# Hand-over of the low-part weight split from the query tiles to the expert-table tiles on the Vector engine

A Trainium2 kernel in raw Bass, reviewed for correctness before it was run.

## The reference

~~~python
import math
import jax, jax.numpy as jnp
from jax import lax
import numpy as np
D_MODEL = 1024
BATCH = 1
SEQ = 512
DEPTH = 2
HEAD_DIM = 64
N_Q_HEADS = 16
N_KV_HEADS = 4
Q_PER_KV = N_Q_HEADS // N_KV_HEADS
WINDOW = 128
BLOCK = 128
ROPE_THETA = 10000.0
ATTN_Q_W = N_Q_HEADS * HEAD_DIM
ATTN_KV_W = N_KV_HEADS * HEAD_DIM
CONV_DIM = D_MODEL
CONV_WIDTH = 31
IN_COLS = ATTN_Q_W + 2 * ATTN_KV_W + 2 * CONV_DIM + 2 * D_MODEL
N_KEYS = 128
N_EXPERTS = N_KEYS * N_KEYS
N_RET_HEADS = 8
D_KEY = 256
HALF_KEY = D_KEY // 2
TOPK_HALF = 16
TOPK = 16
PEER_CHUNK = 128
EPS = 1e-6
NEG_INF = -1e30
kernel_name = "hybrid_swa_conformer_peer_adaln"
def rms_norm(x, g):
    xf = x.astype(jnp.float32)
    y = xf * lax.rsqrt(jnp.mean(xf * xf, axis=-1, keepdims=True) + EPS)
    return (y * g.astype(jnp.float32)).astype(x.dtype)
def layer_norm(x, g, b):
    xf = x.astype(jnp.float32)
    mu = jnp.mean(xf, axis=-1, keepdims=True)
    var = jnp.mean(jnp.square(xf - mu), axis=-1, keepdims=True)
    y = (xf - mu) * lax.rsqrt(var + EPS)
    return (y * g.astype(jnp.float32) + b.astype(jnp.float32)).astype(x.dtype)
def rope_tables(positions):
    inv = ROPE_THETA ** (-jnp.arange(0, HEAD_DIM, 2, dtype=jnp.float32) / HEAD_DIM)
    ang = positions.astype(jnp.float32)[..., None] * inv
    return jnp.cos(ang)[:, :, None, :], jnp.sin(ang)[:, :, None, :]
def apply_rope(t, cos, sin):
    t1, t2 = jnp.split(t.astype(jnp.float32), 2, axis=-1)
    return jnp.concatenate([t1 * cos - t2 * sin, t2 * cos + t1 * sin], axis=-1).astype(t.dtype)
def sliding_window_attention(q, k, v, sinks):
    B, S = q.shape[0], q.shape[1]
    nb = S // BLOCK
    qb = q.reshape(B, nb, BLOCK, N_KV_HEADS, Q_PER_KV, HEAD_DIM)
    def band(t):
        tb = t.reshape(B, nb, BLOCK, N_KV_HEADS, HEAD_DIM)
        prev = jnp.concatenate([jnp.zeros_like(tb[:, :1]), tb[:, :-1]], axis=1)
        return jnp.concatenate([prev, tb], axis=2)
    kb, vb = band(k), band(v)
    s = jnp.einsum('bnqgrd,bnkgd->bngrqk', qb, kb).astype(jnp.float32) * (HEAD_DIM ** -0.5)
    qi = jnp.arange(BLOCK)[:, None]
    kj = jnp.arange(2 * BLOCK)[None, :]
    diff = qi + BLOCK - kj
    in_window = (diff >= 0) & (diff < WINDOW)
    key_abs = jnp.arange(nb)[:, None, None] * BLOCK + kj[None] - BLOCK
    mask = in_window[None] & (key_abs >= 0)
    s = jnp.where(mask[None, :, None, None], s, NEG_INF)
    sink = sinks.astype(jnp.float32).reshape(N_KV_HEADS, Q_PER_KV)[None, None, :, :, None, None]
    m = jnp.maximum(jnp.max(s, axis=-1, keepdims=True), sink)
    p = jnp.exp(s - m)
    p = p / (jnp.sum(p, axis=-1, keepdims=True) + jnp.exp(sink - m))
    o = jnp.einsum('bngrqk,bnkgd->bnqgrd', p.astype(vb.dtype), vb)
    return o.reshape(B, S, N_Q_HEADS * HEAD_DIM)
def causal_depthwise_conv(u, w, b):
    y = lax.conv_general_dilated(u, w[:, None, :].astype(u.dtype), window_strides=(1,),
                                 padding=[(CONV_WIDTH - 1, 0)],
                                 dimension_numbers=('NWC', 'WIO', 'NWC'),
                                 feature_group_count=u.shape[-1])
    return y + b.astype(u.dtype)
def hybrid_mixer(h, cos, sin, w_in, q_norm_g, k_norm_g, sinks, w_o_attn,
                 conv_w, conv_b, conv_ln_g, conv_ln_b, w_o_conv, w_out):
    B, S, _ = h.shape
    z = h @ w_in
    cuts = [ATTN_Q_W, ATTN_Q_W + ATTN_KV_W, ATTN_Q_W + 2 * ATTN_KV_W,
            ATTN_Q_W + 2 * ATTN_KV_W + 2 * CONV_DIM]
    q, k, v, glu, gates = jnp.split(z, cuts, axis=-1)
    q = apply_rope(rms_norm(q.reshape(B, S, N_Q_HEADS, HEAD_DIM), q_norm_g), cos, sin)
    k = apply_rope(rms_norm(k.reshape(B, S, N_KV_HEADS, HEAD_DIM), k_norm_g), cos, sin)
    v = v.reshape(B, S, N_KV_HEADS, HEAD_DIM)
    attn = sliding_window_attention(q, k, v, sinks) @ w_o_attn
    ga, gb = jnp.split(glu, 2, axis=-1)
    u = ga * jax.nn.sigmoid(gb)
    u = causal_depthwise_conv(u, conv_w, conv_b)
    u = jax.nn.silu(layer_norm(u, conv_ln_g, conv_ln_b))
    conv = u @ w_o_conv
    g_attn, g_conv = jnp.split(gates, 2, axis=-1)
    merged = jax.nn.sigmoid(g_attn) * attn + jax.nn.sigmoid(g_conv) * conv
    return merged @ w_out
def peer(h, w_query, sub_keys, u_tab, v_tab):
    B, S, D = h.shape
    T = B * S
    xt = h.reshape(T, D)
    q = (xt @ w_query).reshape(T, N_RET_HEADS, 2, HALF_KEY)
    s = jnp.einsum('thpd,hpnd->thpn', q, sub_keys).astype(jnp.float32)
    s_half, i_half = lax.top_k(s, TOPK_HALF)
    cand_s = (s_half[:, :, 0, :, None] + s_half[:, :, 1, None, :]).reshape(T, N_RET_HEADS, TOPK_HALF * TOPK_HALF)
    cand_i = (i_half[:, :, 0, :, None] * N_KEYS + i_half[:, :, 1, None, :]).reshape(T, N_RET_HEADS, TOPK_HALF * TOPK_HALF)
    top_s, pos = lax.top_k(cand_s, TOPK)
    ids = jnp.take_along_axis(cand_i, pos, axis=-1)
    gates = jax.nn.softmax(top_s, axis=-1)
    def chunk(args):
        xc, idc, gc = args
        a = jax.nn.gelu(jnp.einsum('chkd,cd->chk', u_tab[idc], xc).astype(jnp.float32), approximate=False)
        coef = (gc * a).astype(xc.dtype)
        return jnp.einsum('chk,chkd->cd', coef, v_tab[idc])
    nc = T // PEER_CHUNK
    y = lax.map(chunk, (xt.reshape(nc, PEER_CHUNK, D),
                        ids.reshape(nc, PEER_CHUNK, N_RET_HEADS, TOPK),
                        gates.reshape(nc, PEER_CHUNK, N_RET_HEADS, TOPK)))
    return y.reshape(B, S, D)
def setup_inputs(seed: int = 0) -> dict:
    key = jax.random.key(seed)
    ks = jax.random.split(key, 24)
    f32 = jnp.float32
    D = D_MODEL
    def nrm(k, shape, scale):
        return jax.random.normal(k, shape, f32) * scale
    x = jax.random.normal(ks[0], (BATCH, SEQ, D), f32)
    c = jax.random.normal(ks[1], (BATCH, D), f32)
    offset = jax.random.randint(ks[2], (BATCH, 1), 0, 1024, dtype=jnp.int32)
    positions = (jnp.arange(SEQ, dtype=jnp.int32)[None, :] + offset).astype(jnp.int32)
    return {
        "x": x,
        "c": c,
        "positions": positions,
        "ada_w": nrm(ks[3], (DEPTH, D, 6 * D), 0.5 * D ** -0.5),
        "ada_b": nrm(ks[4], (DEPTH, 6 * D), 0.01),
        "norm_mix_g": 1.0 + nrm(ks[5], (DEPTH, D), 0.05),
        "w_in": nrm(ks[6], (DEPTH, D, IN_COLS), D ** -0.5),
        "q_norm_g": 1.0 + nrm(ks[7], (DEPTH, HEAD_DIM), 0.05),
        "k_norm_g": 1.0 + nrm(ks[8], (DEPTH, HEAD_DIM), 0.05),
        "attn_sinks": nrm(ks[9], (DEPTH, N_Q_HEADS), 0.5),
        "w_o_attn": nrm(ks[10], (DEPTH, ATTN_Q_W, D), ATTN_Q_W ** -0.5),
        "conv_w": nrm(ks[11], (DEPTH, CONV_WIDTH, CONV_DIM), CONV_WIDTH ** -0.5),
        "conv_b": nrm(ks[12], (DEPTH, CONV_DIM), 0.01),
        "conv_ln_g": 1.0 + nrm(ks[13], (DEPTH, CONV_DIM), 0.05),
        "conv_ln_b": nrm(ks[14], (DEPTH, CONV_DIM), 0.01),
        "w_o_conv": nrm(ks[15], (DEPTH, CONV_DIM, D), CONV_DIM ** -0.5),
        "w_out": nrm(ks[16], (DEPTH, D, D), D ** -0.5),
        "norm_ffn_g": 1.0 + nrm(ks[17], (DEPTH, D), 0.05),
        "peer_w_query": nrm(ks[18], (DEPTH, D, N_RET_HEADS * D_KEY), D ** -0.5),
        "peer_sub_keys": nrm(ks[19], (DEPTH, N_RET_HEADS, 2, N_KEYS, HALF_KEY), HALF_KEY ** -0.5),
        "peer_u": nrm(ks[20], (DEPTH, N_EXPERTS, D), D ** -0.5),
        "peer_v": nrm(ks[21], (DEPTH, N_EXPERTS, D), 0.5),
    }
def reference(x, c, positions, ada_w, ada_b, norm_mix_g, w_in, q_norm_g, k_norm_g, attn_sinks,
              w_o_attn, conv_w, conv_b, conv_ln_g, conv_ln_b, w_o_conv, w_out, norm_ffn_g,
              peer_w_query, peer_sub_keys, peer_u, peer_v):
    cos, sin = rope_tables(positions)
    c_act = jax.nn.silu(c)
    for l in range(DEPTH):
        mod = c_act @ ada_w[l] + ada_b[l]
        sh1, sc1, g1, sh2, sc2, g2 = [m[:, None, :] for m in jnp.split(mod, 6, axis=-1)]
        h = rms_norm(x, norm_mix_g[l]) * (1.0 + sc1) + sh1
        x = x + g1 * hybrid_mixer(h, cos, sin, w_in[l], q_norm_g[l], k_norm_g[l], attn_sinks[l],
                                  w_o_attn[l], conv_w[l], conv_b[l], conv_ln_g[l], conv_ln_b[l],
                                  w_o_conv[l], w_out[l])
        h = rms_norm(x, norm_ffn_g[l]) * (1.0 + sc2) + sh2
        x = x + g2 * peer(h, peer_w_query[l], peer_sub_keys[l], peer_u[l], peer_v[l])
    return x
_drawn_inputs = setup_inputs
def setup_inputs(seed=0):
    import zlib
    import numpy as np
    out = dict(_drawn_inputs(seed))
    spreads = {}
    factors = {'ada_b': 3.225,
     'norm_mix_g': 3.809,
     'q_norm_g': 8.0,
     'k_norm_g': 8.0,
     'attn_sinks': 8.0,
     'conv_b': 8.0,
     'conv_ln_g': 3.986,
     'conv_ln_b': 8.0}
    for name, (base, spread) in spreads.items():
        noise = np.random.default_rng([zlib.crc32(name.encode()), seed]).standard_normal(out[name].shape)
        drawn = base * np.exp(spread * noise) if base else spread * noise
        out[name] = __import__('jax').numpy.asarray(drawn.astype(out[name].dtype))
    for name, factor in factors.items():
        out[name] = (out[name] * factor).astype(out[name].dtype)
    return out
~~~

## The kernel before

This version passed the check below.

Parts that the change does not touch are left out, as marked.

~~~python
from contextlib import ExitStack
import numpy as np
import concourse.bass as bass
from concourse import mybir
F32 = mybir.dt.float32
F32R = mybir.dt.float32r
F16 = mybir.dt.float16
U32 = mybir.dt.uint32
I32 = mybir.dt.int32
ALU = mybir.AluOpType
ACT = mybir.ActivationFunctionType
AX = mybir.AxisListType.X
P = 128
DEPTH, D, T = 2, 1024, 512
C = D // P
HEAD, NKV, R = 64, 4, 4
NB = T // P
TAPS = 31
PAD = TAPS - 1
NKEYS = 128
RH, TOPK = 8, 16
EPS = 1e-6
LOWEST = -3.0e38
EARLY = 2
FIRST_GATES = 4
ND = T - P
NBD = NB - 1
GROUP = 8
GROUPS = ND // GROUP
U_ROUTE = 28
U_POOL = 2
LOW_EVERY = 3000
C_FIRST, C_TILES = 33, 85
HALF = 64
HALF_GROUPS = HALF // GROUP
STORED = ND // HALF - 2
NS = STORED * HALF
PARTS = 16
STORE_TILES = 12
PART = NKEYS // PARTS
EXP_TILE = 27
SLOTS = 4
ADA_ALL = 6 * C
ADA_1 = 2 * C
ADA_2 = 6 * C
LN_STEPS = 2 * C
PAIRS = ((0, 3, TOPK), (3, TOPK, 4))
CAND = sum((a1 - a0) * b for a0, a1, b in PAIRS)
ROW4 = PAIRS[1][0] * TOPK // 4 - PAIRS[1][0]
DOTS_FIRST, DOTS_BY_GROUP = 4, 114
GATE_UP = 32768.0
TOP_STEPS = RH * 45 + NB * 64 + 5
I_K, I_V, I_Q = 2 * EARLY, 2 * EARLY + 2, 2 * EARLY + 4
I_GLU = I_Q + C - 2 * EARLY
I_AG = 28
I_AO = I_AG + FIRST_GATES
I_AP = I_AO + FIRST_GATES
I_CG = 44
I_CP = I_CG + 2 * FIRST_GATES
I_OUT = 60
I_QRY = 68
I_U = 84
I_W = I_U + NKEYS
NT = I_W + NKEYS
NE = I_W
O_GN = 0
O_CW = O_GN + 2 * C
O_CB = O_CW + C * TAPS
O_LG = O_CB + C
O_LB = O_LG + C
O_QG = O_LB + C
O_KG = O_QG + 1
O_SK = O_KG + 1
O_AB = O_SK + NKV * R
O_UB = O_AB + 6 * C
O_VB = O_UB + 1
PL = O_VB + 1
UNITS = NB * NKV
EARLY_TAPS = (0, 0, 0, 0, 5, 4, 3, 2, 2, 2, 2, 3, 3, 3, 3, 3)
UNIT_TAPS = (7, 7, 7, 6) + (8,) * (UNITS - 4)
GATE_TAPS = 7
ADDED = {5: (1, 2, 3, 4), 6: (5,)}
MIDDLE_LOADS = {54: (0, 1), 56: (2, 3), 58: (4, 5, 6), 60: (7, 8, 9, 10), 62: (11, 12, 13, 14),
                64: (15, 16, 17, 18), 66: (19, 20, 21, 22), 67: (23,), 69: (24, 25, 26), 71: (27,),
                76: (28,), 78: (29,), 80: (30,), 82: (31,)}
MIDDLE_USES = {53: (0, 1, 2), 55: (3, 4, 5, 6), 57: (7, 8, 9, 10), 59: (11, 12, 13, 14),
               60: (15, 16), 61: (17, 18), 62: (19, 20), 63: (21, 22), 64: (23,),
               70: (24,), 72: (25,), 74: (26,), 76: (27,), 78: (28,), 80: (29,), 82: (30,), 84: (31,)}
def gate_tile(c):
    return 2 * c if c < EARLY else I_GLU + 2 * c
def unit(u):
    p, n, pair = u // (2 * NB), u // 2 % NB, u % 2
    return n, p, pair
def own(n):
    return P if n == 0 else 0
def dots_by(g):
    sides, between = min(g, HALF_GROUPS) + max(0, g - (STORED + 1) * HALF_GROUPS), min(max(0, g - HALF_GROUPS), STORED * HALF_GROUPS)
    whole = 28 * HALF_GROUPS * 2 + 22 * STORED * HALF_GROUPS
    return DOTS_FIRST + (28 * sides + 22 * between) * DOTS_BY_GROUP // whole
def group_tile(g):
    return C_FIRST + g * C_TILES // GROUPS
def product_tile(g):
    return group_tile(g) + 1
K_ID, K_MEAN, K_BLK, K_PERM, K_IOTA, K_MASK, K_INV, K_EPS, K_EPSK, K_EPSQ = 0, 128, 256, 384, 512, 640, 896, 897, 898, 899
NCON = 900
MAGIC = 12582912.0
PI = float(np.float32(3.1415925))
TP1 = 6.28125
TP2 = float(np.float32(0.00193500518798828125))
TP3 = float(2 * np.pi - TP1 - TP2)
def constants():
    k = np.arange(P)
    con = np.zeros((P, NCON), np.float32)
    con[:, K_ID:K_ID + P] = np.eye(P)
    con[:, K_MEAN:K_MEAN + P] = 1.0 / D
    con[:, K_BLK:K_BLK + P] = (k[:, None] // HEAD == k[None] // HEAD)
    half = HEAD // 2
    con[:, K_IOTA:K_IOTA + P] = k[None]
    diff = k[:, None] + P - np.arange(2 * P)[None]
    seen = (diff >= 0) & (diff < P)
    con[:, K_MASK:K_MASK + 2 * P] = np.where(seen, 0.0, -1e30)
    inv = np.float32(10000.0) ** (-np.arange(0, HEAD, 2, dtype=np.float32) / np.float32(HEAD))
    con[:, K_INV] = np.where(k % HEAD < half, -1.0, 1.0) * inv[k % half]
    con[:, K_EPS] = EPS / D ** 2
    con[:, K_EPSK] = EPS
    con[:, K_EPSQ] = EPS * HEAD
    return con
def build_trunk(nc, stream, u_rows, ada, params_d, keys_d, con_d, x_d, c_d, pos_d, c_scr, g_scr, out_d):
    with ExitStack() as ctx:
        region_base = [nc.sbuf_base]
        def at(name, off_kb, shape, dt=F32):
            return nc.alloc_sbuf_tensor_at(name, shape, dt, offset=off_kb)
        def sem(name):
            return ctx.enter_context(nc.semaphore(name))
        cur = [-(-region_base[0] // 64) * 64]
        def keep(name, shape, dt=F32):
            n = 4
            for d in shape[1:]:
                n *= d
            n = n * mybir.dt.size(dt) // 4
            t = at(name, cur[0], shape, dt)
            cur[0] += -(-n // 64) * 64
            return t
        xT = keep("xT", [P, C, T])
        h_hi_base = cur[0]
        h_hi = keep("h_hi", [P, C, T], F32R)
        h_lo_base = cur[0]
        h_lo = keep("h_lo", [P, C, T], F32R)
        raw_base = cur[0]
        raw = keep("raw", [P, 4, C, P])
        w_lo = at("w_lo", raw_base, [P, 4, C, P], F32R)
        w_hi = keep("w_hi", [P, 4, C, P], F32R)
        con = keep("con", [P, NCON])
        params = keep("params", [P, DEPTH, PL])
        lp = keep("lp", [P, PL])
        cact = keep("cact", [P, D])
        mv = keep("mv", [P, 3 * C])
        md = keep("md", [P, 6 * C])
        gs = keep("gs", [P, 2, C])
        macc = keep("macc", [P, 4])
        spare = keep("spare", [P, 32])
        st = keep("st", [P, 2, 6, R])
        rs = keep("rs", [P, 2 * NB])
        rq = keep("rq", [P, 2, 2 * NB * R])
        cosT = keep("cosT", [P, T])
        sinT = keep("sinT", [P, T])
        cur[0] += 960
        rstd_base = cur[0]
        rstd = keep("rstd", [P, T])
        sq_base = cur[0]
        sq = keep("sq", [P, 2, T])
# ... lines 172 to 178 left out
        KB = 1024
# ... lines 180 to 204 left out
        qk = at("qk", base + 16 * KB, [P, 4, T])
        v16 = at("v16", base + 24 * KB, [P, NB, 2 * RH, TOPK])
        i16 = at("i16", base + 28 * KB, [P, NB, 2 * RH, TOPK], U32)
        eq = at("eq", base + 32 * KB, [P, 2, RH, TOPK, TOPK], F16)
        cand = at("cand", base + 40 * KB, [P, RH, CAND])
        small = base + 48 * KB
        i16h = at("i16h", small, [P, 2, RH, TOPK], F16)
        places = at("places", small + 512, [P, TOPK], F16)
        ab_two = at("ab_two", base + 44 * KB, [P, 2, RH * TOPK, 2], F16)
        t16 = at("t16", base + 45 * KB, [P, NB, RH, TOPK])
        p16 = at("p16", small + 1536, [P, RH, TOPK], U32)
        shifted = at("shifted", small + 2048, [P, 3, RH * TOPK], U32)
        parts = at("parts", small + 3584, [P, 3, RH * TOPK])
        abf = at("abf", small + 5120, [P, 2, RH * TOPK])
        line4 = at("line4", small + 6144, [P, RH * TOPK])
        esum = at("esum", base + 47 * KB, [P, 2, NB, RH])
        row_no = at("row_no", small + 6784, [P, 2, P])
        routed = at("routed", small + 8192, [P, NB, 3, RH * TOPK])
        ij = at("ij", base + 64 * KB, [P, 2, ND], F16)
        gate_hi = at("gate_hi", base + 64 * KB + 1536, [P, ND], F16)
# ... lines 225 to 231 left out
        stage = at("stage", base, [P, 2, NKEYS, HALF])
        keys = at("keys", base + 74 * KB, [P, 2 * RH, NKEYS])
        one_i = at("one_i", base + 74 * KB, [P, 2, GROUP // 2, P, 2], F16)
        one_j = at("one_j", base + 78 * KB, [P, 2, GROUP // 2, P, 2], F16)
# ... lines 236 to 248 left out
        ps = ctx.enter_context(nc.psum_tensor("ps", [P, 8, 512], F32))
# ... lines 250 to 365 left out
        def _(sp):
# ... lines 367 to 379 left out
            with sp.Fori(0, DEPTH) as l:
# ... lines 381 to 411 left out
                with sp.Fori(20 // 4, 52 // 4) as r:
                    for s in range(4):
                        load(s, l * NT + 4 * r + s)
                for i in range(52, I_U):
                    load(i % 4, l * NT + i)
                    for k in MIDDLE_LOADS.get(i, ()):
                        load_middle(k)
                with sp.Fori(I_U // 4, (I_U + U_ROUTE) // 4 + 1) as r:
                    for s in range(4):
                        load(s, l * NT + 4 * r + s)
# ... lines 422 to 427 left out
                for u in range(U_ROUTE + 4, NKEYS + 4):
                    load(u % 4, l * NT + I_U + u)
                    for hb in range(STORED):
                        at = u - 4 - product_tile((hb + 1) * HALF_GROUPS - 1) - 1
# ... lines 432 to 488 left out
        def _(pe):
# ... lines 490 to 499 left out
            with pe.Fori(0, DEPTH) as l:
# ... lines 501 to 674 left out
                half_scores(0)
                for i in range(I_QRY + 2, I_U):
                    proj(i, h_hi, h_lo)
                    half_scores(i - 1 - I_QRY)
                half_scores(I_U - 1 - I_QRY)
                pe.wait_ge(id_r, 1)
                for c in range(C):
# ... lines 682 to 685 left out
                def u_tiles(u0, n):
                    with pe.Fori(0, n // 4) as r:
                        for s in range(4):
                            product(s, l * NT + I_U + u0 + 4 * r + s,
                                    l * (NE // 2) + (I_U + u0) // 2 + 2 * r + s // 2 + 1, h_hi, h_lo, t0=P)
                def u_tile(u):
                    product(u % 4, l * NT + I_U + u, l * (NE // 2) + (I_U + u) // 2 + 1, h_hi, h_lo, t0=P)
                def c_group(g):
                    pe.wait_ge(lr_done, l * GROUPS + g + 1)
# ... lines 695 to 717 left out
                W_ORDER = tuple(range(2, C)) + (0, 1)
# ... lines 719 to 754 left out
        def _(act):
# ... lines 756 to 774 left out
            with act.Fori(0, DEPTH) as l:
# ... lines 776 to 962 left out
                def half_scores_in(hp):
# ... lines 964 to 966 left out
                    nc.scalar.copy(S_ring[:, hp % 8], ps[:, 2 + hp % 4].rearrange("t (b n) -> t b n", b=NB)).then_inc(r_ev, 1)
                for i in range(I_QRY, I_U):
                    high_at(i + 2)
                    act.wait_ge(tile_done, l * NT + i + 5)
                    nc.scalar.copy(qk[:, i % 4], ps[:, i % 2]).then_inc(bank_read[i % 2], 1)
                    if i > I_QRY:
                        half_scores_in(i - 1 - I_QRY)
                half_scores_in(I_U - 1 - I_QRY)
                act.wait_ge(h_tr, l + 1)
                for k in range(2):
                    nc.scalar.copy(h_tok[:, 4 * k:4 * k + 4, 0:P],
                                   ps[:, 6 + k].rearrange("t (c d) -> t c d", c=4)).then_inc(h_ev, 1)
                def u_tile(u):
                    high_at(I_U + u + 2)
                    b = u % 2
                    act.wait_ge(g_st[b], (l * (NKEYS // 2) + u // 2) * 16 + 16)
                    act.wait_ge(tile_done, l * NT + I_U + u + 5)
                    nc.scalar.activation(g_out[:, b], ps[:, b, 0:ND], ACT.Gelu).then_inc(bank_read[b], 1)
                    act.wait_ge(bank_read[b], read_no(I_U + u))
                    act.dma_start(g_scr[u], g_out[:, b]).then_inc(g_st[b], 16)
                def coef_high(s, r):
# ... lines 988 to 1038 left out
        def _(dve):
# ... lines 1040 to 1108 left out
            with dve.Fori(0, DEPTH) as l:
                def w_low(i):
                    dve.wait_ge(hi_done, l * NT + i + 1)
                    nc.vector.tensor_tensor(w_lo[:, i % 4], raw[:, i % 4], w_hi[:, i % 4].bitcast(F32),
# ... lines 1113 to 1226 left out
                for i in range(I_Q + C):
                    w_low(i + 2)
                    if i < I_K and i % 2 == 1:
                        gated(i // 2)
# ... lines 1231 to 1245 left out
                for u in range(UNITS):
# ... lines 1247 to 1254 left out
                    if u + 2 < UNITS:
                        masked(u + 2)
                    w_low(I_Q + C + u + 2)
                    taps(UNIT_TAPS[u] - UNIT_TAPS[u] // 2)
                    if u == 2 * (C - EARLY):
# ... lines 1260 to 1264 left out
                for i in range(I_AO, I_CG):
                    taps(GATE_TAPS)
                    w_low(i + 2)
                    if i < I_AP:
                        m = i - I_AO
                        dve.wait_ge(bank_read[m % 2], read_no(I_AG + m))
                        attn_gated(m, i, agate[:, m])
                    elif i % 2 == 1:
                        m = FIRST_GATES + (i - I_AP) // 2
                        dve.wait_ge(bank_read[0], read_no(i - 1))
                        attn_gated(m, i, sg[:, m % 2])
                w_low(I_CG + 2)
                taps(C * TAPS)
                dve.wait_ge(ln_mm, l * (C + 5) + C)
                for c in range(C):
                    nc.vector.tensor_tensor(yT[:, c], yT[:, c], ps[:, 7], ALU.subtract).then_inc(ln_step, 1)
                    if c == 2:
                        w_low(I_CG + 3)
                w_low(I_CG + 4)
                dve.wait_ge(ln_sq, l * C + 6)
                nc.vector.tensor_tensor(x_squares[:, 4], x_squares[:, 4], x_squares[:, 5], ALU.add).then_inc(ln_sum, 1)
                dve.wait_ge(ln_sq, l * C + C)
                nc.vector.tensor_tensor(x_squares[:, 6], x_squares[:, 6], x_squares[:, 7], ALU.add).then_inc(ln_sum, 1)
                dve.wait_ge(ln_sum, 3 * l + 2)
                nc.vector.tensor_tensor(x_squares[:, 4], x_squares[:, 4], x_squares[:, 6], ALU.add).then_inc(ln_sum, 1)
                w_low(I_CG + 5)
                dve.wait_ge(ln_root, l + 1)
                nc.vector.reciprocal(rstd[:], rstd[:]).then_inc(ln_inv, 1)
                dve.wait_ge(ln_inv, l + 1)
                def conv_low(c):
                    dve.wait_ge(ln_hi, l * C + c + 1)
                    nc.vector.tensor_tensor(n_lo[:, c], hs[:, c % 2], n_hi[:, c].bitcast(F32),
                                            ALU.subtract).then_inc(ln_lo, 1)
                for c in range(C):
                    if c >= 2:
                        dve.wait_ge(ln_silu, l * C + c - 1)
                    nc.vector.tensor_tensor(hx[:, c % 2], yT[:, c], rstd[:], ALU.mult).then_inc(ln_step, 1)
                    if c >= 1:
                        conv_low(c - 1)
                conv_low(C - 1)
                for m in range(C):
                    if m < FIRST_GATES:
                        i = I_CG + FIRST_GATES + m
                        w_low(i + 2)
                        dve.wait_ge(tile_done, l * NT + i + 5)
                        dve.wait_ge(bank_read[m % 2], read_no(I_CG + m))
                        if m >= 2:
                            dve.wait_ge(late_gate, 2 * l + m - 1)
                        b, gate = m % 2, cgate[:, m]
                    else:
                        i = I_CG + 2 * m + 1
                        w_low(i + 1)
                        w_low(i + 2)
                        dve.wait_ge(bank_read[0], read_no(i - 1))
                        dve.wait_ge(tile_done, l * NT + i + 5)
                        b, gate = 1, sg[:, m % 2]
                    if m < 2:
                        dve.wait_ge(ln_silu, (l + 1) * C)
                    nc.vector.tensor_tensor(hx[:, m % 2], ps[:, b], gate, ALU.mult).then_inc(bank_read[b], 1)
                    dve.wait_ge(bank_read[b], read_no(i))
                    nc.vector.tensor_tensor(hx[:, m % 2], hx[:, m % 2], qT[:, m], ALU.add).then_inc(mrg, 1)
                    middle_rows(i) if m < C - 1 else None
                    dve.wait_ge(mrg_hi, l * C + m + 1)
                    nc.vector.tensor_tensor(o_lo[:, m], hx[:, m % 2], o_hi[:, m].bitcast(F32),
                                            ALU.subtract).then_inc(mrg_lo, 1)
                middle_rows(I_OUT - 1)
                dve.wait_ge(mod_step, l * ADA_ALL + ADA_1 + C + 1)
                nc.vector.tensor_tensor(md[:, 2 * C:3 * C], md[:, 2 * C:3 * C], lp[:, O_AB + 2 * C:O_AB + 3 * C],
                                        ALU.add).then_inc(mod_sum, 1)
                dve.wait_ge(mod_sum, 4 * l + 2)
                def add_square(c):
                    dve.wait_ge(sq_done, l * C + c + 1)
                    if c >= 2:
                        dve.wait_ge(sq_added, l * (C - 2) + c - 1)
                    nc.vector.tensor_tensor(x_squares[:, 0], x_squares[:, 0], x_squares[:, c], ALU.add).then_inc(sq_added, 1)
                for c in range(C):
                    i = I_OUT + c
                    if c == C - 1:
                        add_square(C - 2)
                    if i + 2 < I_QRY:
                        w_low(i + 2)
                    dve.wait_ge(tile_done, l * NT + i + 5)
                    nc.vector.scalar_tensor_tensor(out=xT[:, c], in0=ps[:, c % 2], scalar=md[:, 2 * C + c:2 * C + c + 1],
                                                   in1=xT[:, c], op0=ALU.mult, op1=ALU.add).then_inc(bank_read[c % 2], 1)
                    middle_rows(i)
                    for k in ADDED.get(c, ()):
                        add_square(k)
                    if i == I_OUT + 4:
                        dve.wait_ge(mod_step, l * ADA_ALL + 5 * C + 1)
                        nc.vector.tensor_tensor(md[:, 3 * C:5 * C], md[:, 3 * C:5 * C], lp[:, O_AB + 3 * C:O_AB + 5 * C],
                                                ALU.add).then_inc(mod_sum, 1)
                        dve.wait_ge(mod_sum, 4 * l + 3)
                        nc.vector.scalar_tensor_tensor(out=gs[:, 1], in0=md[:, 4 * C:5 * C], scalar=1.0, in1=lp[:, C:2 * C],
                                                       op0=ALU.add, op1=ALU.mult).then_inc(lay, 1)
                w_low(I_QRY)
                w_low(I_QRY + 1)
                norm(1)
                count = [0]
                dots = [0]
                lows = [U_POOL]
                spent = [LOW_EVERY]
                def u_low():
                    u = lows[0]
                    lows[0] += 1
                    dve.wait_ge(hi_done, l * NT + I_U + u + 1)
                    nc.vector.tensor_tensor(w_lo[:, u % 4], raw[:, u % 4], w_hi[:, u % 4].bitcast(F32),
                                            ALU.subtract).then_inc(lo_done, 1)
                def mark(ins, ns=0):
                    count[0] += 1
                    ins.then_inc(top_step, 1)
                    spent[0] += ns
                    if ns and spent[0] >= LOW_EVERY:
                        spent[0] -= LOW_EVERY
                        u_low()
                def settle():
                    dve.wait_ge(top_step, l * TOP_STEPS + count[0])
                def guard():
                    mark(nc.vector.memset(spare[:, 0:1], 0.0))
                def dot():
                    n, k = dots[0], dots[0] % SLOTS
                    dots[0] += 1
                    dve.wait_ge(row_in[k], (l * (2 * P // SLOTS) + n // SLOTS + 1) * 16)
                    row = gbuf[:, k].rearrange("t (c d) -> t c d", c=C)
                    nc.vector.tensor_tensor_reduce(out=row, in0=row, in1=h_tok[:, :, 0:P], scale=1.0, scalar=0.0,
                                                   op0=ALU.mult, op1=ALU.add,
                                                   accum_out=a_sp[:, n:n + 1]).then_inc(row_used, 1)
                def top16(segments, ns=0):
                    def found(r8):
                        for vals, ids, src in segments:
                            mark(nc.vector.max(vals[:, 8 * r8:8 * r8 + 8], src), ns)
                        settle()
                        guard()
                        for vals, ids, src in segments:
                            mark(nc.vector.max_index(ids[:, 8 * r8:8 * r8 + 8], vals[:, 8 * r8:8 * r8 + 8], src), ns)
                    found(0)
                    settle()
                    guard()
                    for vals, ids, src in segments:
                        mark(nc.vector.match_replace(src, vals[:, 0:8], src, LOWEST), ns)
                    settle()
                    guard()
                    found(1)
                in_pairs = numbers[:].rearrange("k (o n) b -> k o n b", o=1)
                for b in range(RH):
                    w_low(I_QRY + 2 * b + 2)
                    w_low(I_QRY + 2 * b + 3)
                    dve.wait_ge(r_ev, l * 16 + 2 * b + 2)
                    guard()
                    top16([(v16[:, tt, hp], i16[:, tt, hp], S_ring[:, hp % 8, tt])
                           for hp in (2 * b, 2 * b + 1) for tt in range(NB)])
                    settle()
                    nc.vector.memset(spare[:, 21 + b:22 + b], 0.0).then_inc(s_read, 1)
                    middle_rows(I_QRY + 2 * b + 2)
                dve.wait_ge(mod_step, l * ADA_ALL + ADA_ALL + 1)
                nc.vector.tensor_tensor(md[:, 5 * C:6 * C], md[:, 5 * C:6 * C], lp[:, O_AB + 5 * C:O_AB + 6 * C],
                                        ALU.add).then_inc(mod_sum, 1)
                dve.wait_ge(lo_done, l * NT + I_U + U_POOL + 4)
                nc.vector.memset(spare[:, 0:1], 0.0)
                for tt in range(NB):
                    v4 = v16[:, tt].rearrange("t (h p) k -> t h p k", p=2)
                    c0 = 0
                    for a0, a1, nb in PAIRS:
                        n = (a1 - a0) * nb
                        mark(nc.vector.tensor_tensor(
                            cand[:, :, c0:c0 + n].rearrange("t h (a b) -> t h a b", b=nb),
                            v4[:, :, 0, a0:a1].rearrange("t h (k o) -> t h k o", o=1).broadcast_to([P, RH, a1 - a0, nb]),
                            v4[:, :, 1, 0:nb].rearrange("t h (o k) -> t h o k", o=1).broadcast_to([P, RH, a1 - a0, nb]),
                            ALU.add), 500)
                        c0 += n
                    mark(nc.vector.tensor_copy(i16h[:].rearrange("t p h k -> t h p k"),
                                               i16[:, tt].rearrange("t (h p) k -> t h p k", p=2)), 350)
                    mark(nc.vector.tensor_copy(places[:], iota[:, 0:TOPK]), 100)
                    settle()
                    guard()
                    top16([(t16[:, tt, h], p16[:, h], cand[:, h]) for h in range(RH)], 210)
                    settle()
                    pos = p16[:].rearrange("t h k -> t (h k)")
                    mark(nc.vector.tensor_scalar(shifted[:, 0], pos, 4, None, ALU.logical_shift_right), 200)
                    mark(nc.vector.tensor_scalar(shifted[:, 1], pos, 2, None, ALU.logical_shift_right), 200)
                    mark(nc.vector.tensor_copy(parts[:, 2], pos), 250)
                    settle()
                    if tt == NB - 1:
                        mark(nc.vector.tensor_copy(esum[:, 0].rearrange("t b (h o) -> t (b h) o", o=1),
                                                   t16[:].rearrange("t b h k -> t (b h) k")[:, :, 0:1]))
                        settle()
                        nc.vector.tensor_tensor(t16[:].rearrange("t b h k -> t (b h) k"), t16[:].rearrange("t b h k -> t (b h) k"),
                                                esum[:, 0].rearrange("t b (h o) -> t (b h) o", o=1)
                                                .broadcast_to([P, NB * RH, TOPK]), ALU.subtract).then_inc(g_exp, 1)
                    mark(nc.vector.tensor_copy(parts[:, 0:2], shifted[:, 0:2]), 350)
                    settle()
                    mark(nc.vector.scalar_tensor_tensor(out=abf[:, 0], in0=parts[:, 1], scalar=float(ROW4), in1=parts[:, 0],
                                                        op0=ALU.subtract, op1=ALU.max), 300)
                    settle()
                    mark(nc.vector.tensor_scalar(line4[:], abf[:, 0], 4.0, float(4 * ROW4), ALU.mult, ALU.add), 300)
                    settle()
                    mark(nc.vector.scalar_tensor_tensor(out=line4[:], in0=abf[:, 0], scalar=float(TOPK), in1=line4[:],
                                                        op0=ALU.mult, op1=ALU.min), 300)
                    settle()
                    mark(nc.vector.tensor_tensor(abf[:, 1], parts[:, 2], line4[:], ALU.subtract), 300)
                    settle()
                    mark(nc.vector.tensor_copy(ab_two[:], abf[:].rearrange("t p (k o) -> t p k o", o=1)
                                               .broadcast_to([P, 2, RH * TOPK, 2])), 600)
                    settle()
                    n = 2 * RH * TOPK
                    mark(nc.vector.tensor_tensor(
                        eq[:].rearrange("t p h k (a b) -> t (p h k) a b", b=2),
                        ab_two[:].rearrange("t p k (o b) -> t (p k) o b", o=1).broadcast_to([P, n, TOPK // 2, 2]),
                        places[:].rearrange("t (o a b) -> t o a b", o=1, b=2).broadcast_to([P, n, TOPK // 2, 2]),
                        ALU.is_equal), 2250)
                    settle()
                    e3 = eq[:].rearrange("t p h k a -> t (p h) k a")
                    mark(nc.vector.tensor_tensor(
                        e3, e3, i16h[:].rearrange("t p h (o a) -> t (p h) o a", o=1).broadcast_to([P, 2 * RH, TOPK, TOPK]),
                        ALU.mult), 2250)
                    settle()
                    e2 = eq[:].rearrange("t p h k a -> t (p h k) a")
                    for half in (8, 4, 2):
                        mark(nc.vector.tensor_tensor(e2[:, :, 0:half], e2[:, :, 0:half], e2[:, :, half:2 * half], ALU.add), 150 * half)
                        settle()
                    mark(nc.vector.tensor_tensor(routed[:, tt, 0:2].rearrange("t p (k o) -> t (p k) o", o=1),
                                                 e2[:, :, 0:1], e2[:, :, 1:2], ALU.add), 400)
                    settle()
                    if tt == 0:
                        mark(nc.vector.scalar_tensor_tensor(out=row_no[:, 0], in0=routed[:, 0, 0], scalar=float(NKEYS),
                                                            in1=routed[:, 0, 1], op0=ALU.mult, op1=ALU.add))
                        mark(nc.vector.scalar_tensor_tensor(out=row_no[:, 1], in0=routed[:, 0, 1], scalar=float(P),
                                                            in1=routed[:, 0, 0], op0=ALU.mult, op1=ALU.add))
                        settle()
                        nc.vector.tensor_scalar(ids_v[:], row_no[:, 1], lp[:, O_VB:O_VB + 1], None, ALU.add)
                        nc.vector.tensor_scalar(ids_u[:], row_no[:, 0], lp[:, O_UB:O_UB + 1], None,
                                                ALU.add).then_inc(ids_in, 1)
                dve.wait_ge(g_exp, 2 * l + 2)
                mark(nc.vector.tensor_reduce(esum[:, 1].rearrange("t b h -> t (b h)"), t16[:].rearrange("t b h k -> t (b h) k"),
                                             AX, ALU.add))
                settle()
                mark(nc.vector.reciprocal(esum[:, 0], esum[:, 1]))
                settle()
                for t0, t1, gates in ((1, NB, routed[:, 1:NB, 2]), (0, 1, g_sp[:].rearrange("t (o n) -> t o n", o=1))):
                    ins = nc.vector.tensor_tensor(gates.rearrange("t b (h k) -> t b h k", h=RH), t16[:, t0:t1],
                                                  esum[:, 0, t0:t1].rearrange("t b (h o) -> t b h o", o=1)
                                                  .broadcast_to([P, t1 - t0, RH, TOPK]), ALU.mult)
                    if t0:
                        ins.then_inc(rt_ready, 1)
                assert count[0] == TOP_STEPS, count[0]
                while lows[0] < U_ROUTE + 3:
                    u_low()
                dve.wait_ge(h_ev, 2 * l + 2)
                for n in range(DOTS_FIRST):
                    dot()
                    if n == 1:
                        u_low()
                for tt in range(1, NB):
                    dve.wait_ge(rt_tr, l * NBD + tt)
                    cols, gate = slice(P * (tt - 1), P * tt), ps[:, 2 + tt, 2 * P:3 * P]
                    nc.vector.tensor_scalar(gate_hi[:, cols], gate, GATE_UP, None, ALU.mult).then_inc(gate_high, 1)
                    nc.vector.tensor_copy(ij[:, :, cols], ps[:, 2 + tt, 0:2 * P].rearrange("k (c t) -> k c t", c=2))
                    dve.wait_ge(gate_high, l * NBD + tt)
                    nc.vector.scalar_tensor_tensor(out=gate_lo[:, cols], in0=gate, scalar=GATE_UP, in1=gate_hi[:, cols],
                                                   op0=ALU.mult, op1=ALU.subtract).then_inc(rt_ev, 1)
                dve.wait_ge(rt_ev, (l + 1) * NBD)
                cube = [P, GROUP // 2, NKEYS, 2]
                def spread_out(x, g):
                    return x[:, GROUP * g:GROUP * (g + 1)].rearrange("k (a o b) -> k a o b", o=1, b=2).broadcast_to(cube)
                for g in range(GROUPS):
                    while lows[0] <= min(group_tile(g) + 1, NKEYS - 1):
                        u_low()
                    dve.wait_ge(c_mm, l * 2 * GROUPS + 2 * g + 2)
                    nc.vector.tensor_tensor(one_j[:, g % 2], in_pairs.broadcast_to(cube), spread_out(ij[:, 1], g),
                                            ALU.is_equal).then_inc(j_done, 1)
                    nc.vector.tensor_tensor(one_i[:, g % 2], in_pairs.broadcast_to(cube), spread_out(ij[:, 0], g), ALU.is_equal)
                    dve.wait_ge(j_done, l * GROUPS + g + 1)
                    nc.vector.tensor_tensor(gated_hi[:, g % 2], one_j[:, g % 2], spread_out(gate_hi, g), ALU.mult)
                    nc.vector.tensor_tensor(gated_lo[:, g % 2], one_j[:, g % 2], spread_out(gate_lo, g),
                                            ALU.mult).then_inc(lr_done, 1)
                    while dots[0] < dots_by(g + 1):
                        dot()
                while lows[0] < NKEYS:
                    u_low()
                    dot()
                while dots[0] < P:
                    dot()
                def weigh(k, r):
                    at_k = dve.snap(4 * r + k)
                    dve.wait_ge(row_in[k % 4], (l * (2 * P // SLOTS) + P // SLOTS + r + k // 4 + 1) * 16)
                    dve.wait_ge(row_used, l * 2 * P + P + 4 * r + k + 4)
                    nc.vector.scalar_tensor_tensor(out=y_sp[:], in0=gbuf[:, k % 4], scalar=a_sp[:, bass.ds(at_k, 1)],
                                                   in1=y_sp[:], op0=ALU.mult, op1=ALU.add).then_inc(row_used, 1)
                def mix(k, r):
# ... lines 1553 to 1608 left out
                prepare(l + 1)
                w_low(NT)
                w_low(NT + 1)
                for c in range(C):
                    dve.wait_ge(y_tr, l * C + c + 1)
# ... lines 1614 to 1616 left out
_OUT = [((1, T, D), "float32")]
def lay_tiles(w):
    return w.reshape(C, P, -1, P).transpose(2, 1, 0, 3)
def kernel(**inputs):
# ... lines 1621 to 1643 left out
    params = np.concatenate([
# ... lines 1645 to 1647 left out
        np.tile(a["q_norm_g"], (1, 2)).T[:, :, None], np.tile(a["k_norm_g"], (1, 2)).T[:, :, None],
# ... lines 1649 to 1651 left out
    arrays = {
# ... lines 1653 to 1655 left out
        "params_in": params,
        "sub_keys": a["peer_sub_keys"].reshape(DEPTH, 2 * RH, NKEYS, P).transpose(0, 3, 1, 2),
        "constants": constants(),
        "x_in": a["x"][0].T.reshape(C, P, T).transpose(1, 0, 2),
# ... lines 1660 to 1664 left out
    aps = [nc.dram_tensor(k, v.shape, mybir.dt.from_np(v.dtype), kind="ExternalInput").ap() for k, v in arrays.items()]
    c_scr = nc.dram_tensor("c_scratch", (STORED, P, NKEYS, HALF), F32).ap()
    g_scr = nc.dram_tensor("gelu_scratch", (NKEYS, P, ND), F32).ap()
    out = nc.dram_tensor("trunk_out", (P, C, T), F32, kind="ExternalOutput").ap()
# ... lines 1669 to 1673 left out
~~~

## The change

The Vector engine computes the low half of every weight tile in tile order, and the Tensor engine's product waits for it. The change moves the low half of expert tile 2 ahead of the last routing top-16 block, so that the Tensor engine has three expert tiles ready while that block runs. `U_POOL` rises to 3 so that the paced `u_low` sequence starts at tile 3 and the self-wait on `lo_done` counts the extra tile.

~~~diff
--- before.py
+++ after.py
@@ -27,9 +27,9 @@
 NBD = NB - 1
 GROUP = 8
 GROUPS = ND // GROUP
 U_ROUTE = 28
-U_POOL = 2
+U_POOL = 3
 LOW_EVERY = 3000
 C_FIRST, C_TILES = 33, 85
 HALF = 64
 HALF_GROUPS = HALF // GROUP
@@ -1408,8 +1408,10 @@
                 for b in range(RH):
                     w_low(I_QRY + 2 * b + 2)
                     w_low(I_QRY + 2 * b + 3)
                     dve.wait_ge(r_ev, l * 16 + 2 * b + 2)
+                    if b == RH - 1:
+                        w_low(I_U + 2)
                     guard()
                     top16([(v16[:, tt, hp], i16[:, tt, hp], S_ring[:, hp % 8, tt])
                            for hp in (2 * b, 2 * b + 1) for tt in range(NB)])
                     settle()
~~~

## The check

The check is the build for the chip, then a run in the instruction-level simulator with its race detector on. The run must end, and the outputs must be finite and agree with the reference within bounds. The ways it can end:

A. it passes
B. a data race: two accesses to the same memory (SBUF, PSUM or DRAM) that nothing orders, a PSUM bank conflict among them
C. a semaphore race: a wait that different increments can meet, or an increment or clear that is not ordered with a wait and can change what the wait sees
D. deadlock or hang: instructions wait on each other for ever, whether the build finds the cycle, the simulator stops, or the run times out
E. NaN or inf turns up in an output or on the way
F. wrong values: finite, but they differ from the reference by more than the check allows
G. a read of memory that was never written or still holds another tile's data, or an access out of bounds
H. the build refuses the kernel: no space, an operand or instruction that the hardware rules do not allow, or a check of the builder such as low-precision accumulation
I. the chip stops the program with an error

## The review, before the run

**Order and count of `lo_done`.** With `I_QRY = 68` and `I_U = 84`, the pair at `b = 7` is `w_low(84)` and `w_low(85)`. The new call is `w_low(86)`. `lows = [U_POOL]` then starts at u = 3, which is tile 87. No tile is skipped or done twice, and increments stay in tile order, so a Tensor-engine wait for a given tile still meets that tile's increment.

**The self-wait.** `dve.wait_ge(lo_done, l * NT + I_U + U_POOL + 4)` rises from l·NT+90 to l·NT+91. Exactly one more increment now precedes it in the same queue. The earlier version passed, so the hidden offset of at least 4 exists, and the new value is reached.

**Deadlock at the new call.** This place deserves the least trust. `w_low(86)` waits for `hi_done >= l*NT + 87`.
- The Scalar engine gives that in `u_tile(0)` through `high_at(I_U + u + 2)`. This comes after `half_scores_in(15)`, `act.wait_ge(h_tr, l + 1)` and two `h_tok` copies.
- `h_tr` comes from the Tensor engine's transposes after `half_scores(15)`. The visible wait there is `id_r >= 1`, a one-time event. Banks 6 and 7 are disjoint from the score banks 2 to 5.
- Score copies reuse an 8-slot `S_ring`, so hp 14 and 15 need the top-16 of b = 3 finished, not b = 7. The preceding `r_ev` wait of l·16+16 shows that they were already copied.
- The load of tile 86 reuses slot 2 after tile 82, whose low half was done at `b = 6`. The last `load_middle` before it, row 31 at i = 82, can need at most row 30, used at `b = 6`. Row 31's own use after the top-16 of `b = 7` gates no load of tile 86.

No visible edge leads back to the blocked Vector engine. A few lines of the transpose loop are hidden, which leaves a small doubt.

**Deadlock in the paced part.** One trip of `tt` charges 19650 ns. Four trips plus the initial 3000 give 81600, so 27 calls of `u_low`. They cover u = 3..29, where they covered 2..28.
- Before the `g_exp` increment at `tt = 3` the sum is 72450, so 24 calls, the last for u = 26. That needs `high_at` from `u_tile(24)`, before `EXP_TILE = 27`.
- u = 29 falls at the `half = 2` add, after DVE has incremented `g_exp`. It needs `u_tile(27)` started, so at most the exponential done and tile 26 multiplied. Neither needs `rt_ready`.
- Before `dve.wait_ge(g_exp, 2 * l + 2)`, low halves through 29 exist. The Scalar engine can therefore reach the exponential.
- `while lows[0] < U_ROUTE + 3` now runs once instead of twice. It leaves `lows` at 31, so everything later is identical, dots included.
- SP's loop loads u = 0..31 without other work, so tile 29 is loaded after tile 25.

**Data hazards.** `w_lo` lies over `raw`. The wait on `hi_done` orders the in-place subtraction after the Scalar engine's read, as for every other tile. The slot is refilled only after its product. The lead grows by one tile, but `hi_done` still bounds it, because `high_at` follows the load.

**Weakened order.** Tile 86's product may now run before the last top-16 and the first `cand` write. It reads `h_hi`, `h_lo` and slot 2 and writes bank 0, and `g_out[:, 0]` was already in use by u = 0. Nothing the top-16 reads is newly overwritten. Routing, the gathers and the exponential are gated by `rt_ready`, `ids_in` and `g_exp`.

**Counts and build.** `w_low` does not touch `top_step`, so the `TOP_STEPS` assertion and every `settle` value hold. The guard still precedes the first `max`. The number of low subtractions per layer is unchanged.

**Numerics.** The same subtraction is applied to the same tile, so values do not move. No new buffer is read, so no unwritten memory is exposed.

Chances: A 0.91, B 0.02, C 0.01, D 0.04, E 0.003, F 0.01, G 0.003, H 0.003, I 0.001.

Forecast: A.

## The result

The version passed the check.

## An earlier try

An earlier version of this change failed with a data race:

~~~text
RaceCondition: Single-core race (core 0)
WRITE(spare_63) without proper synchronization with prior op WRITE(spare_63) which is DVE instruction #1191, but this WRITE is only synchronized with DVE instructions through #1185.
Prior Instruction I-20673 : DVE Memset wait:S[r_ev]>=R[DVE_tmp_19148] out=[dt.float32@spare_63_set:[[32, 128], [1, 1]]] mode=Const constant=0  update:S[top_step]++1
Current Instruction I-20678 : DVE Memset out=[dt.float32@spare_63_set:[[32, 128], [1, 1]]] mode=Const constant=0  update:S[top_step]++1
~~~

From that version to this one:

~~~diff
--- before.py
+++ after.py
@@ -43,19 +43,19 @@
 ADA_ALL = 6 * C
 ADA_1 = 2 * C
 ADA_2 = 6 * C
 LN_STEPS = 2 * C
 PAIRS = ((0, 3, TOPK), (3, TOPK, 4))
 CAND = sum((a1 - a0) * b for a0, a1, b in PAIRS)
 ROW4 = PAIRS[1][0] * TOPK // 4 - PAIRS[1][0]
 DOTS_FIRST, DOTS_BY_GROUP = 4, 114
 GATE_UP = 32768.0
-TOP_STEPS = RH * 45 + NB * 64 + 6
+TOP_STEPS = RH * 45 + NB * 64 + 5
 I_K, I_V, I_Q = 2 * EARLY, 2 * EARLY + 2, 2 * EARLY + 4
 I_GLU = I_Q + C - 2 * EARLY
 I_AG = 28
 I_AO = I_AG + FIRST_GATES
 I_AP = I_AO + FIRST_GATES
 I_CG = 44
 I_CP = I_CG + 2 * FIRST_GATES
 I_OUT = 60
 I_QRY = 68
@@ -1404,19 +1404,18 @@
                     settle()
                     guard()
                     found(1)
                 in_pairs = numbers[:].rearrange("k (o n) b -> k o n b", o=1)
                 for b in range(RH):
                     w_low(I_QRY + 2 * b + 2)
                     w_low(I_QRY + 2 * b + 3)
                     dve.wait_ge(r_ev, l * 16 + 2 * b + 2)
                     if b == RH - 1:
-                        guard()
                         w_low(I_U + 2)
                     guard()
                     top16([(v16[:, tt, hp], i16[:, tt, hp], S_ring[:, hp % 8, tt])
                            for hp in (2 * b, 2 * b + 1) for tt in range(NB)])
                     settle()
                     nc.vector.memset(spare[:, 21 + b:22 + b], 0.0).then_inc(s_read, 1)
                     middle_rows(I_QRY + 2 * b + 2)
                 dve.wait_ge(mod_step, l * ADA_ALL + ADA_ALL + 1)
                 nc.vector.tensor_tensor(md[:, 5 * C:6 * C], md[:, 5 * C:6 * C], lp[:, O_AB + 5 * C:O_AB + 6 * C],
~~~

## Which parts matter

Each of these was run through the same check:

- the change without its part at lines 31 to 31 (from `U_POOL = 2`) of the kernel before: failed with a data race ("RaceCondition: Single-core race (core 0) / WRITE(w_lo_53) without proper synchronization with prior op READ(w_lo_53) which is PE instruction #2482, but this WRITE is only synchronized with PE instructions through #2431. / Prior Instruction I-9377 :  PE Matmult out=[dt.float32@ps_set:[[4096, 128], [1, 384]]] in=[dt.float32r@h_hi_50_set+128:[[4096, 128], [1, 384]], dt.float32r@w_lo_53_set+2048:[[4096, 128], [1, 128]]] start_tensor_calc=False stop_tensor_calc=False tile_size=(128, 128) tile_position=(0, 0) ")
- the change without its part at lines 1412 to 1412 (from `guard()`) of the kernel before: deadlocked ("DeadlockException: Deadlock detected! / simulate(): machine quiescent with 43 timeline(s) still parked — deadlock: /   core 0 I-15402: parked on SemWait { wait: SyncWait { sync_type: semaphore, id: 106, ant_name: Some("tile_done"), wait_mode: sem_ge_reg, wait_value: None, wait_reg: Some("Activation_tmp_15399") }, receive_overhead_ns: 8 }")

## Why

**Each tile's low half is written once, in order.** The last pair in the score loop, at `b = 7`, is `w_low(84)` and `w_low(85)`. The new `w_low(I_U + 2)` is tile 86, and `lows = [U_POOL]` then starts `u_low` at tile 87. The two edits only work together, and the runs with one part left out show both halves of that.

With `U_POOL` left at 2, tile 86 is handled by the new call and again by the first `u_low`. That second call's wait on `hi_done` is already met, so nothing holds it back from the product that reads the slot. The run ended in a race of a write to `w_lo` with a PE read. The read starts at offset 2048, which is slot 2 (2·8·128), and its matmul's output has 384 columns, which fits an expert tile of slot 2 such as tile 86. The tool names no tile and the writing instruction is not printed. `w_lo` also lies over `raw`, so the repeat would subtract the high half from a low half. The race was reported first.

With `U_POOL = 3` and no `w_low(I_U + 2)`, tile 86 never gets a low half. The kernel before passed with a self-wait of l·NT+90 standing behind `w_low(85)`, so tile i brings `lo_done` to at least l·NT+i+5 (the deadlock below fits exactly that count), provided only the low subtractions raise it, as in the printed lines. In code order:
- `w_low(85)` is the last increment.
- `dve.wait_ge(lo_done, l * NT + I_U + U_POOL + 4)` is the next step on this semaphore and asks for l·NT+91.
- Every further increment stands behind that wait on the same engine.

The run deadlocked. The one parked wait printed is the Scalar engine's on `tile_done`. Its value sits in a register, and the Vector engine's own parked wait is not printed.

**The write to `spare[:, 0:1]`.** Every `guard()` writes the same column. In this version the guard at `b = 7` follows the `settle()` after the top-16 of the trip before it. That `settle()` waits for all counted `top_step` increments, the last guard's included. The memset after it writes column 21 + b, and `w_low`, as far as it is printed, does not write `spare`. The body of `middle_rows`, which ends the trip, is left out; it stands at the same place in the kernel before, which passed.

The earlier try put one more `guard()` before `w_low(I_U + 2)`, with `TOP_STEPS` raised to match. Two guards then stood with only `w_low` between them. `w_low` waits on `hi_done`, which says nothing about the first memset. The race detector refused the second write against the first, although both run on DVE. Removing that guard and restoring `+ 5` gave the version that passes.

**The wait inside `w_low(I_U + 2)`.** The waiter is the Vector engine, before the top-16 of `b = 7`. The other side is the Scalar engine's `high_at(I_U + u + 2)` in `u_tile(0)`, after `half_scores_in(15)`. The preceding wait for `r_ev` at l·16+16 shows that those score copies are done. Slot 2 last held tile 82, whose `w_low` ran at `b = 6`. Placed at `b = 5`, the call would stand ahead of `w_low(82)`, which tile 86's load should need by way of slot 2. That would probably hang (not run; the load's own waits are left out).

**The paced part.** Each `tt` charges 19650 ns, so with the starting 3000 there are 27 calls. They now cover u = 3 to 29. The loop up to `U_ROUTE + 3` then adds one call where it added two, and both versions leave it at 31. The tile sequence after that point is the same as before.

The runs do not settle whether the earlier low half saves time, nor how many other placements would also pass.

## On a chip

No run shown was on a chip. The Trainium skill's page "VectorE: DVE Perf Modes" states that the pipeline drain alone does not make a same-engine read-after-write safe, so the `settle()` waits matter there too. That the extra tile of lead shortens the kernel rests on nothing shown.

## The review in hindsight

The forecast was right. The deciding step was "No tile is skipped or done twice, and increments stay in tile order", together with the self-wait counted as one more increment against one more required. The two runs with a part left out failed in ways that fit those points: a double write in one and a missing increment in the other.

One thing was left unsaid, though the change does not alter it from the version that passed. "The guard still precedes the first `max`" covers only what follows the guard. The review never said what orders the guard's write to `spare[:, 0:1]` after the previous guard's write. The answer was printed: the `settle()` after the top-16 in each trip of the `b` loop. The earlier try raced on exactly that column, so naming that line would have closed the question.

The 27 paced calls and the 24 before `g_exp` recount correctly. The deadlock argument at the new call admitted that lines were hidden, which was fair.

## What to carry to other kernels

When one step of a counted sequence is moved by hand, check that the start index of the remaining sequence moves with it. Here one edit without the other gave a race or a deadlock. Check also that the increments a self-wait asks of its own engine stand before it in that queue. Where two instructions of one engine write a shared scratch column, check which completed wait covers the first write before the second: here a neighbouring instruction that waits on another semaphore did not provide it, and the race detector refused the pair.
